# A change to a kernel

A Trainium2 kernel in raw Bass. Each change is traced through the code before it is run; then its result is given, and at the end why.

## The inputs

From the reference program:

~~~python
D_MODEL = 1024
BATCH = 1
SEQ = 256
DEPTH = 2
HEAD_DIM = 128
N_MEM_TOK = 256
MEM_HEADS = 4
MEM_W = MEM_HEADS * HEAD_DIM
A_GROUPS = ((128, 1), (512, 4), (2048, 16))
N_A_GROUPS = len(A_GROUPS)
A_HEADS = 8
A_W = A_HEADS * HEAD_DIM
B_Q_HEADS = 8
B_KV_HEADS = 2
B_GROUP = B_Q_HEADS // B_KV_HEADS
B_W = B_Q_HEADS * HEAD_DIM
B_KV_W = B_KV_HEADS * HEAD_DIM
MIX_W = A_W
BRANCH_W = MIX_W + MEM_W
IN_A = 3 * N_A_GROUPS * A_W + MEM_W + BRANCH_W
IN_B = B_W + 2 * B_KV_W + MEM_W + BRANCH_W
ROPE_THETA = 500000.0
ROT_DIM_A = HEAD_DIM // 4
AXIAL_THETA = 10000.0
GRID_W = 64
Q_BLOCK = 128
EPS = 1e-6
N_A = (DEPTH + 1) // 2
N_B = DEPTH // 2
HEAD_DIM_2 = 64
ROPE_THETA_2 = 10000.0
A_KV_HEADS = 2
A_WINDOW = 128
B_HEADS = 4
IDX_HEADS = 4
IDX_DIM = 64
IDX_TOPK_MAX = 256
IDX_W_SCALE = (IDX_HEADS * IDX_DIM) ** -0.5
C_HEADS = 4
C_NOPE = 64
C_ROPE = 32
C_V = 64
C_Q_RANK = 256
C_KV_RANK = 128
A_Q = A_HEADS * HEAD_DIM_2
A_KV = A_KV_HEADS * HEAD_DIM_2
B_KV = HEAD_DIM_2
def setup_inputs(seed=0):
    out = dict(first_inputs(seed))
    for name, value in second_inputs(seed + 1).items():
        if name != "x":
            out[name + "_2"] = value
    return out
def setup_inputs(seed=0):
    import zlib
    import numpy as np
    out = dict(_drawn_inputs(seed))
    spreads = {}
    factors = {'norm_g': 3.528,
     'mem_norm_g': 8.0,
     'mem_qn_g': 8.0,
     'mem_kn_g': 7.062,
     'qn_a': 8.0,
     'kn_a': 8.0,
     'qn_b': 8.0,
     'kn_b': 8.0,
     'attn_sinks_2': 22.945,
     'c_q_norm_g_2': 8.0,
     'c_kv_norm_g_2': 8.0}
    for name, (base, spread) in spreads.items():
        noise = np.random.default_rng([zlib.crc32(name.encode()), seed]).standard_normal(out[name].shape)
        drawn = base * np.exp(spread * noise) if base else spread * noise
        out[name] = __import__('jax').numpy.asarray(drawn.astype(out[name].dtype))
    for name, factor in factors.items():
        out[name] = (out[name] * factor).astype(out[name].dtype)
    return out
~~~

## The kernel

This version passes the check below. Parts that the changes do not touch are left out, as marked.

~~~python
TOK, D, P = 256, 1024, 128
BIG = 1e30
MARK = -3e38
def constants():
    import numpy as np
    f = np.float32
    parts, cols, at = ([], []), {}, [0, 0]
    def put(name, a, n=0):
        a = np.ascontiguousarray(a, dtype=f).reshape(P, -1)
        cols[name] = (at[n], at[n] + a.shape[1])
        at[n] += a.shape[1]
        parts[n].append(a)
# ... lines 13 to 45 left out
    table("R", angles(pos, 32, 10000.0, True), 32, 1)
# ... lines 47 to 85 left out
def program(nc, t, out, cols, keep):
# ... lines 87 to 121 left out
    qkv_set = [sb(f"qkv{s}", P, 3, 2, 512) for s in range(2)]
    qkv = [[q[:, n, :, :] for n in range(3)] for q in qkv_set]
# ... lines 124 to 166 left out
    QC, KVC, KF = qkv[0]
# ... lines 168 to 187 left out
    xs = [sb(f"xs{n}", P, 2, D, at=(f"qkv{n}", 0), dt=F32R) for n in range(2)]
# ... lines 189 to 191 left out
    ys = [[sb(f"ys{g}{n}", P, D, at=(f"qkv{n}", 4096 * g) if g < 3 else ("arena", 4096 * n), dt=F32R) for n in range(2)] for g in range(4)]
# ... lines 193 to 202 left out
    ROWS = [("qa0", "qa1", "qa2"), ("ka0", "ka1", "ka2"), ("qb",), ("kb",), ("mq0", "mq1"), ("mk0", "mk1"), ("rb",)]
# ... lines 204 to 213 left out
    def R(name):
        a, b = row_at[name]
        return rows[:, a:b]
# ... lines 217 to 239 left out
    cols_slab("mk0", t["w_mem_kv"][0], 0, 512)
# ... lines 241 to 249 left out
    for n in OUT_ORDER:
        slab(f"o0{n}", 1024, by_rows(t["w_out"][0], 4 * n))
# ... lines 252 to 259 left out
    for n in OUT_ORDER_1:
        slab(f"o1{n}", 1024, by_rows(t["w_out"][1], 4 * n))
# ... lines 262 to 310 left out
    def write(pe, act, dve, pool, sp, branch):
# ... lines 312 to 375 left out
        pe_ahead, pe_to, pe_upto = move(pe, pe_step)
        act_ahead, act_to, act_upto = move(act, act_step)
        dve_ahead, dve_to, dve_upto = move(dve, dve_step)
# ... lines 379 to 387 left out
        def to_heads(name, lhs, ready, dst, key=None):
# ... lines 389 to 444 left out
        def pe_out_step(name, x, w, q):
            label = name[:2]
            order = {"o0": OUT_ORDER, "o1": OUT_ORDER_1}.get(label, [0, 1])
# ... lines 448 to 458 left out
                        mm.then_inc(w_used, 1)
                        done["out", label, 1, 1] = (w_used, q + 1)
                    elif k == steps - 1:
                        mm.then_inc(*pe.did("out", label, i, n))
            if k == steps - 1:
                turn["proj"] = 2
        def pe_out_last_two(label, meanwhile):
            q = pe.q
            pe.q += 2
            k = 10 if label[0] == "o" else 6
            y = y_chunks(label, k, 2)
            for i in range(2):
                for d in range(2):
                    meanwhile(i, d)
                    w = quarter_parts(q + d)
                    pe.wait_ge((w_low, q + d + 1), at("yT", label, k) if label[0] == "o" else at("yT", label, k, i))
                    for n in range(2):
                        mm = mm3(banks[2 * i + n].t[:, :], [z[:, d, i * P:(i + 1) * P] for z in y], [z[:, 0, n * 512:(n + 1) * 512] for z in w], False, d == 1)
                        if i == 1 and n == 1:
                            mm.then_inc(w_used, 1)
                        elif d == 1:
# ... lines 480 to 488 stand in the diff
                    dve.e.scalar_tensor_tensor(x, x, 1.0, banks[2 * i + n].t[:, :], MUL, ADD).then_inc(*dve.did("added", label, i, n))
        def att_bank(event, free):
            turn["att"] = (turn["att"] + 1) % 4
            b = bank_of[event] = banks[4 + turn["att"]]
            pe.wait_ge(b.free)
            b.free = free
            return b
        def pe_flip(key, src, n, ready, taken="act"):
            for j0 in range(0, n, 2):
                k = min(2, n - j0)
                b = att_bank((*key, j0), at(*key, j0))
                pe.wait_ge(*ready)
                for j in range(j0, j0 + k):
                    for i in range(2):
                        o = b.t[:, (j - j0) * TOK + i * P:(j - j0) * TOK + (i + 1) * P]
                        tr = pe.e.transpose(o, src(i, j), ident)
                tr.then_inc(*pe.did("turned", *key, j0))
        def flipped(key, j0, n):
            return bank_of[(*key, j0)].t[:, 0:min(2, n - j0) * TOK].rearrange("p (j n) -> p j n", n=TOK)
        def act_flip(key, n, dst):
            for j0 in range(0, n, 2):
                act.wait_ge(at("turned", *key, j0))
                act.e.activation(dst[:, j0:min(n, j0 + 2), :], flipped(key, j0, n), COPY).then_inc(*act.did(*key, j0))
        def act_flip_high(key, n, dst, gain=None, meanwhile=nothing):
            for j0 in range(0, n, 2):
# ... lines 514 to 516 left out
                if gain is None:
                    act.e.activation(dst[:, j0:j0 + 2, :], o, COPY).then_inc(*act.did("high", *key, j0))
                else:
                    for j in range(2):
                        act.e.activation(dst[:, j0 + j, :], o[:, j, :], COPY, scale=gain[:, j0 + j:j0 + j + 1]).then_inc(*act.did("high", *key, j0))
        def dve_flip_low(key, n, dst, gain=None, meanwhile=nothing):
            for j0 in range(0, n, 2):
# ... lines 524 to 526 left out
                if gain is None:
                    dve.e.tensor_tensor(dst[1][:, j0:j0 + 2, :], o, dst[0][:, j0:j0 + 2, :].bitcast(F32), SUB).then_inc(*dve.did(*key, j0))
                else:
                    for j in range(2):
                        dve.e.scalar_tensor_tensor(dst[1][:, j0 + j, :], o[:, j, :], gain[:, j0 + j:j0 + j + 1],
# ... lines 532 to 537 left out
        def dve_root(key, ss, n, scale, eps, r=None):
# ... lines 539 to 543 left out
            dve.follow().tensor_tensor(a, a, y, MUL).then_inc(*dve.did())
            dve.follow().scalar_tensor_tensor(r, a, 1.5, y, ADD, MUL).then_inc(*dve.did("scale", *key))
            return r
        def act_rows_norm(key, src, sq, *ready):
            ss = small(2, "ss", *key)
            for i in range(2):
                act.wait_ge(ready[min(i, len(ready) - 1)])
                act.e.activation(sq[:, i, :], src[:, i, :], SQUARE, accum_out=ss[:, i:i + 1]).then_inc(*act.did("sum", *key))
            act_root(key, ss, 2, 1.0 / D, "eps6")
        def factor(key):
            a = 2 * ["mem", "x"].index(key[0]) + 4 * key[1]
            return factors[:, a:a + 2]
        def dve_rows_factor(key):
            dve.wait_ge(at("sum", *key))
            dve_root(key, small(2, "ss", *key), 2, 1.0 / D, "eps6", factor(key))
        def pe_head_norm(rope=True):
            pe_ahead(3 if rope else 2)
        def act_head_norm(key, buf, ready, free, n=4, rope=True, off=0):
            w = n * P
            act.wait_ge(ready, *free)
            act.e.activation(T0[:, :, 0:w], buf[:, :, off:off + w], SQUARE).then_inc(*act.did("squares", *key))
# ... lines 565 to 571 stand in the diff
            dve_ahead(1)
            ss = small(2 * n, "ss", *key)
            dve.wait_ge(at("squares", *key))
            dve.follow().tensor_reduce(ss.rearrange("p (t h) -> p t h", t=2), sq.rearrange("p t (h d) -> p t h d", d=P), AX, ADD).then_inc(*dve.did("sum", *key))
            r = dve_root(key, ss, 2 * n, 1.0 / P, "eps6")
# ... lines 577 to 582 stand in the diff
            s = T0[:, :, 0:n * 2 * half].rearrange("p t (h d) -> p t h d", h=n)
            for x in range(2):
                dve.follow().tensor_tensor(
                    s[:, :, :, x * half:(x + 1) * half], v[:, :, :, (1 - x) * half:(2 - x) * half],
                    bc(TS[half][idx][:, :, x * half:(x + 1) * half].unsqueeze(2), [P, 2, n, half]), MUL).then_inc(*dve.did())
            dve_ahead(1)
            dve.follow().tensor_tensor(v, v, bc(TA[:, idx, :, :].unsqueeze(2), [P, 2, n, P]), MUL).then_inc(*dve.did())
            r32 = v[:, :, :, 0:2 * half]
            dve.follow().tensor_tensor(r32, r32, s, ADD).then_inc(*dve.did("heads", *key))
        def dve_tables(idx, c, s, half, gains):
            dve.wait_ge((d_const, 16), (d_rows, 112))
            for n, gname in enumerate(gains):
                g = R(gname)
                dve.follow().tensor_tensor(TA[:, idx + n, :, :], K(c, 2), bc(g.unsqueeze(1), [P, 2, P]), MUL).then_inc(*dve.did())
                for x in range(2):
                    dve.follow().tensor_tensor(
                        TS[half][idx + n][:, :, x * half:(x + 1) * half], K(s, 2)[:, :, x * half:(x + 1) * half],
                        bc(g[:, (1 - x) * half:(2 - x) * half].unsqueeze(1), [P, 2, half]), MUL).then_inc(*dve.did("tables", c))
        class Unit:
            def __init__(self, name, i, nk, qh, kh, vh, dv, scale, mask, mx, den, emit, ready, v_ready, sink=None, k0=0, n_banks=None, all_by_act=False):
                self.name, self.i, self.nk, self.qh, self.kh, self.vh, self.dv, self.scale, self.mask = name, i, nk, qh, kh, vh, dv, scale, mask
# ... lines 604 to 688 left out
        def pe_run(units, between, behind_scores=nothing):
            for n, u in enumerate(units):
                pe_scores(u)
                behind_scores(n)
                if n:
                    pe_turn(units[n - 1])
                between(2 * n)
                if n:
                    pe_values(units[n - 1])
                between(2 * n + 1)
            pe_turn(units[-1])
            between(2 * len(units))
            pe_values(units[-1])
        def act_run(units, between, behind_scores=nothing):
            for n, u in enumerate(units):
                behind_scores(n)
                if n:
                    act_turn(units[n - 1])
# ... lines 707 to 709 left out
            act_turn(units[-1])
            between(2 * len(units))
        def dve_run(units, between, behind_scores=nothing):
            for n, u in enumerate(units):
                if n:
                    dve_turn(units[n - 1])
                dve_max(u)
                dve_sink(u)
                behind_scores(n)
                between(2 * n)
                if n:
                    units[n - 1].emit(units[n - 1])
                between(2 * n + 1)
            dve_turn(units[-1])
            between(2 * len(units))
            units[-1].emit(units[-1])
        def act_silu(name, step, *free):
            n = int(name[2])
            g, o = G[:, :, n * 512:(n + 1) * 512], T0[:, :, 512:1024]
            if step == 0:
                act.wait_ge(*free)
                act.wait_ge(kept(name))
                act.e.activation(o, g, EXP, scale=-1.0).then_inc(*act.did("sigmoid", name, 0))
            else:
                act.wait_ge(at("sigmoid", name, step - 1))
                if step == 1:
                    act.e.activation(o, o, LN, bias=1.0).then_inc(*act.did("sigmoid", name, 1))
                else:
                    act.e.activation(o, o, EXP, scale=-1.0).then_inc(*act.did("sigmoid", name, 2))
        def dve_silu(name):
            n = int(name[2])
            g, o = G[:, :, n * 512:(n + 1) * 512], T0[:, :, 512:1024]
            dve.wait_ge(at("sigmoid", name, 2))
            dve.follow().tensor_tensor(g, g, o, MUL).then_inc(*dve.did("silu", name))
# ... lines 744 to 746 left out
        def pe_flip_y(label, a, n, src, *ready):
            for j0 in range(0, n, 2):
                b = att_bank(("yT", label, a + j0), at("yT", label, a + j0))
                pe.wait_ge(*ready)
                for j in range(j0, j0 + 2):
                    for i in range(2):
                        o = b.t[:, (j - j0) * TOK:(j - j0 + 1) * TOK]
                        if label == "o0":
# ... lines 755 to 761 left out
        def act_flip_y(label, a, n):
            for j0 in range(a, a + n, 2):
                (high, _), o = y_columns(label, j0)
                act.wait_ge(at("turned", "yT", label, j0))
                act.e.activation(high, o, COPY).then_inc(*act.did("high", "yT", label, j0))
        def dve_flip_y(label, a, n):
            for j0 in range(a, a + n, 2):
                (high, low), o = y_columns(label, j0)
                dve.wait_ge(at("high", "yT", label, j0))
                dve.e.tensor_tensor(low, o, high.bitcast(F32), SUB).then_inc(*dve.did("yT", label, j0))
# ... lines 772 to 788 left out
        def dve_gated(label, n):
            c = slice(n * 512, (n + 1) * 512)
            dve.follow().tensor_tensor(Y[:, :, c], Y[:, :, c], G[:, :, c], MUL).then_inc(*dve.did("gated", label, n))
        def gate_dst(n):
            return lambda i: G[:, i, n * 512:(n + 1) * 512]
        for n, dst in (("mk0", qkv[1][1]), ("mv0", mV)):
            to_heads(n, mhT, lambda kk, i: at("mhT", 0, kk - kk % 2), lambda i, dst=dst: dst[:, i, :], ("mem", 0))
        for n, dst in (("mk1", qkv[1][1]), ("mv1", mV)):
# ... lines 797 to 799 left out
        for u in range(6):
            for n in range(3):
                from_h(f"a{u}{n}", "A", lambda i, u=u, n=n: qkv[u % 2][n][:, i, :])
        from_h("mq0", "A", lambda i: qkv[0][0][:, i, :])
        from_h("mq1", "B", lambda i: qkv[1][0][:, i, :])
        from_h("bkv", "B", lambda i: qkv[0][2][:, i, :])
        for n in range(2):
            from_h(f"bq{n}", "B", lambda i, n=n: qkv[0][n][:, i, :])
# ... lines 808 to 810 left out
        kvb = qkv[0][2]
        def few(n):
            return mx1[:, n % 4, :], den1[:, n % 4, :]
        def group_emit(hb, g, i):
            def emit(u):
# ... lines 816 to 821 left out
                else:
# ... lines 823 to 825 left out
                    dve.follow().tensor_tensor(Y[:, i, hb * 512:(hb + 1) * 512], oG[:, 0, i, :], oG[:, 1, i, :], ADD).then_inc(*dve.did("gated", "o0", hb))
            return emit
        def group_units(u):
            hb, g = UN[u]
            v = qkv[u % 2][2]
# ... lines 831 to 833 left out
        def mem_units(l):
            return [Unit(("mem", l, i), i, 2, lambda s: qTm[l][:, s, :], lambda s: mKT[:, s, :], lambda s, kt: mV[:, kt, s * P:(s + 1) * P], P, SC, None,
                         *few(i), dve_normalized(Y[:, i, 1024:1536].rearrange("p (h d) -> p h d", h=4), P),
                         [at("qTm", l, 2), at("mKT", l, 2)], [kept(f"mv{l}")]) for i in range(2)]
# ... lines 838 to 842 left out
        def chunk(buf, off=0):
            return lambda i, j: buf[:, i, off + j * P:off + (j + 1) * P]
# ... lines 845 to 872 left out
            act.e.dma_start(const[:, keep:keep + t["const2"].shape[1]], t["const2"]).then_inc(d_late, 16)
            act.e.dma_start(wr[:, :, :], t["w_router_2"].rearrange("(k p) n -> p k n", p=P)).then_inc(d_late, 16)
        def act_load_ln(l, n, *free):
            act.wait_ge(*free)
            for x, w in enumerate("gb"):
                act.e.dma_start(lnw[:, x, :], t[f"ln{n}_{w}_2"][l].unsqueeze(0).to_broadcast([P, D])).then_inc(d_ln, 16)
        def ln_loaded(l, n):
            return d_ln, 32 * (2 * l + n)
        def act_load_u(l, *free):
            act.wait_ge(*free)
            act.e.dma_start(wuq[:, :, :], t["w_uq_2"][l].rearrange("(k p) n -> p k n", p=P)).then_inc(d_u, 16)
            act.e.dma_start(wukv[:, :], t["w_ukv_2"][l]).then_inc(d_u, 16)
        LINE = [("a12", "g00"), ("a22", "g01"), ("a32", None), ("a42", None), ("a52", "g02"), (None, None)]
        def pe_layer_a():
            pe.wait_ge((d_id, 64))
            b = att_bank(("gains",), at("gcol"))
            pe.e.transpose(b.t[:, 0:48], grow[:, :], ident[0:48, 0:48]).then_inc(*pe.did("gains"))
            pe_flip(("mhT", 0), chunk(M0), 8, [(d_mem[0], 16), (d_mem[1], 16)])
            pe_upto("mv0")
            pe_ahead(2)
            pe_ahead(4)
# ... lines 894 to 900 stand in the diff
                first, more = LINE[u]
                if first:
                    pe_upto(first)
                pe_head_norm()
                if u == 5:
                    pe_ahead(1)
                    pe_gated("o0", 0, OUT_ORDER)
                    pe_upto("o00", 4)
                    pe_ahead(2)
                else:
                    pe_head_norm()
                pe_flip(("qT", u), chunk(qkv[u % 2][0]), 4, [at("heads", "q", u)])
                pe_ahead(2 if u == 5 else 3)
                pe_flip(("kT", u), chunk(qkv[u % 2][1]), 4, [at("heads", "k", u)])
                units = group_units(u)
                if more:
                    pe_upto(more)
                if u == 4:
                    pe_to("mq0")
                    pe_head_norm(rope=False)
                    def between(n):
                        if n == 1:
                            pe_flip(("qTm", 0), chunk(qkv[0][0]), 4, [at("heads", "mq", 0)])
                        pe_ahead(1 - n % 2)
                    pe_run(units + mem_units(0), between)
                    pe_to("a52")
# ... lines 927 to 933 stand in the diff
                else:
                    pe_run(units, lambda n: pe_ahead(1 - n % 2))
                    pe_to(first)
        def act_layer_a():
            act.wait_ge(at("gains"))
            act.e.activation(gcol[:, :], bank_of["gains",].t[:, 0:48], COPY).then_inc(*act.did("gcol"))
            act.wait_ge(at("gcol"))
            act_flip_high(("mhT", 0), 8, mhT[0], gcol[:, 16:24], lambda j0: act_cut(j0 // 2))
            act_rows_norm(("mem", 0), M0, M1, (d_mem[0], 16), (d_mem[1], 16))
            act_upto("mv0")
            act_ahead(2)
            act_rows_norm(("x", 0), T0, M1, (d_x0, 64))
            act_ahead(4)
# ... lines 947 to 953 stand in the diff
            for u in range(6):
                first, more = LINE[u]
                if first:
# ... lines 957 to 974 stand in the diff
                    act_upto(more)
                if u == 4:
                    act_to("mq0")
                    act_head_norm(("mq", 0), qkv[0][0], kept("mq0"), [t0_free], rope=False)
                    t0_free = at("heads", "mq", 0)
                    def between(n):
                        if n == 1:
                            act_flip(("qTm", 0), 4, qTm[0])
                        act_ahead(1 - n % 2)
                    act_run(units + mem_units(0), between)
                    act_to("a52")
                elif u == 5:
                    act_flip_y("o0", 4, 4)
                    act_upto("o00", 8)
                    def between(n):
                        if n in (0, 2):
                            act_shares(n // 2)
                        act_ahead(1 - n % 2)
                    act_run(units, between)
                    act_ahead(1)
                    act_flip_y("o0", 8, 4)
                    act_upto("o00", 12)
                else:
                    def between(n, u=u):
                        act_ahead(1 - n % 2)
                        if u in (1, 2) and n < 3:
                            act_silu(f"g0{u - 1}", n, at("silu", "g00") if u == 2 else None)
                        if u == 2 and n == 2:
                            act_mix(0)
                    act_run(units, between)
                    act_to(first)
        def dve_layer_a():
            dve.wait_ge((d_id, 64))
            dve.e.tensor_copy(identR[:, :], ident).then_inc(*dve.did())
            dve.e.tensor_scalar(zeroR[:, :], ident[:, 0:1], 0.0, None, MUL).then_inc(*dve.did("identR"))
            dve.wait_ge(at("gcol"))
            dve_flip_low(("mhT", 0), 8, mhT, gcol[:, 16:24], lambda j0: dve_cut(j0 // 2))
            dve_rows_factor(("mem", 0))
            dve_upto("mv0")
            dve_ahead(2)
            dve_rows_factor(("x", 0))
# ... lines 1016 to 1024 stand in the diff
            for u in range(6):
                first, more = LINE[u]
                hb, g = UN[u]
                dve.wait_ge((d_const, 16), masked)
                if g:
                    dve.follow().tensor_copy(maskR[:, 0, 0:P], K(f"mA{g}")).then_inc(*dve.did("mask", u))
                else:
                    dve.follow().tensor_copy(maskR[:, :, :], K("mA0", 2)).then_inc(*dve.did("mask", u))
                masked = at("scores", ("A", u, 1), 0 if g else 1)
                if first:
                    dve_upto(first)
                dve_head_norm(("q", u), qkv[u % 2][0], idx=2 * g, half=16)
                if u == 5:
# ... lines 1038 to 1043 stand in the diff
                    dve_upto(more)
# ... lines 1045 to 1055 stand in the diff
                        if n in (0, 2):
                            dve_tile_shares(n // 2)
                        dve_ahead(1 - n % 2)
                    dve_run(units, between)
                    dve_ahead(1)
                    dve_flip_y("o0", 8, 4)
                    dve_upto("o00", 12)
# ... lines 1063 to 1068 stand in the diff
                            dve_shares(0)
                            dve_shared(0, 0, range(5))
                        if u == 3 and n == 1:
                            dve_shared(0, 1, range(2))
                        if u == 3 and n == 4:
                            dve_shared(0, 1, range(2, 5))
                    dve_run(units, between)
                    dve_to(first)
        def mix_e3(hb):
            return small(24, "e3", hb)
        def act_mix(hb):
            act.wait_ge(at("below", hb))
            act.e.activation(mix_e3(hb), mix_e3(hb), EXP, scale=SC).then_inc(*act.did("weights", hb))
        def dve_shares(hb):
            M, SS = small(8, "M", hb), small(8, "SS", hb)
            e3 = mix_e3(hb).rearrange("p (g n) -> p g n", g=3)
            m3 = mxA[:, :, :, :].rearrange("p g t h -> p g (t h)")
            d3 = denA[:, :, :, :].rearrange("p g t h -> p g (t h)")
            dve.wait_ge(at("exp", ("A", 3 * hb + 2, 1), 1))
            dve.follow().tensor_tensor(M, m3[:, 0, :], m3[:, 1, :], MAX).then_inc(*dve.did())
            dve.follow().tensor_tensor(M, M, m3[:, 2, :], MAX).then_inc(*dve.did())
            dve.follow().tensor_tensor(e3, m3, bc(M.unsqueeze(1), [P, 3, 8]), SUB).then_inc(*dve.did("below", hb))
# ... lines 1091 to 1096 left out
        def dve_shared(hb, i, steps):
# ... lines 1098 to 1110 left out
            if 4 in steps and late:
                dve.follow().tensor_tensor(oG[:, 0, i, :], oG[:, 0, i, :], oG[:, 2, i, :], ADD).then_inc(*dve.did())
                dve.follow().tensor_tensor(Y[:, i, 0:512], oG[:, 0, i, :], gate, MUL).then_inc(*dve.did("gated", "o0", 0))
# ... lines 1114 to 1142 left out
        def pe_layer_b():
# ... lines 1144 to 1148 left out
            pe_ahead(3)
            pe_flip(("hT", "B"), chunk(X), 8, [at("added", "o0", 1, 1)])
# ... lines 1151 to 1153 left out
            pe_ahead(2)
            pe_flip(("mKT", 1), chunk(qkv[1][1]), 4, [at("heads", "mk", 1)])
            pe_to("mq1")
            pe_head_norm(rope=False)
            pe_ahead(2)
            pe_flip(("qTm", 1), chunk(qkv[1][0]), 4, [at("heads", "mq", 1)])
            pe_ahead(1)
# ... lines 1161 to 1164 left out
            pe_ahead(3)
            pe_flip(("kTB",), chunk(kvb), 2, [at("heads", "kB")])
            pe_flip(("qTB", 0), chunk(qkv[0][0]), 4, [at("heads", "qB", 0)])
            def between(n):
                pe_ahead(1)
# ... lines 1170 to 1172 left out
                if n == 5:
                    pe_flip(("qTB", 1), chunk(qkv[0][1]), 4, [at("heads", "qB", 1)])
                if n == 7:
                    pe_gated("o1", 2, OUT_ORDER_1)
                    pe_ahead(1)
# ... lines 1178 to 1180 left out
                if n == 11:
                    pe_gated("o1", 0, OUT_ORDER_1)
                    pe_upto("o12", 8)
            pe_run(mem_units(1) + pair_units(), between)
            pe_ahead(2)
            pe_gated("o1", 1, OUT_ORDER_1)
            while pe.q < end("o11") - 2:
                pe_step()
            pe_out_last_two("o1", lambda i, d: pe_flip_x(0, 0, X, [at("added", "o1", 0, c) for c in range(2)]) if (i, d) == (1, 1) else None)
        def act_layer_b():
# ... lines 1191 to 1194 left out
            act_to("o01")
            act_upto("mv1")
            act_rows_norm(("x", 1), X, T0, at("added", "o0", 1, 1))
            act_ahead(3)
            act_flip_high(("hT", "B"), 8, hT[0], gcol[:, 8:16])
            act_upto("g11")
            act_to("mk1")
            act_head_norm(("mk", 1), qkv[1][1], kept("mk1"), [at("hT", "B", 6)], rope=False)
            act_ahead(2)
            act_flip(("mKT", 1), 4, mKT)
            act_to("mq1")
            act_head_norm(("mq", 1), qkv[1][0], kept("mq1"), [at("heads", "mk", 1)], rope=False)
            act_ahead(2)
            act_flip(("qTm", 1), 4, qTm[1])
            act_ahead(1)
            act_to("bkv")
            act_head_norm(("kB",), kvb, kept("bkv"), [at("heads", "mq", 1)], n=2)
            act_to("bq0")
            act_head_norm(("qB", 0), qkv[0][0], kept("bq0"), [at("heads", "kB")])
            act_ahead(3)
            act_flip(("kTB",), 2, kT)
# ... lines 1216 to 1221 stand in the diff
                    act_head_norm(("qB", 1), qkv[0][1], kept("bq1"), [at("heads", "qB", 0)])
                if n == 2:
                    act_silu("g12", 0)
                    act_silu("g12", 1)
                if n == 3:
# ... lines 1227 to 1241 stand in the diff
                    act_silu("g11", 1)
                if n == 11:
                    act_flip_y("o1", 4, 4)
                    act_upto("o12", 8)
                    act_silu("g11", 2)
            units = mem_units(1) + pair_units()
            act_run(units, between)
            act_ahead(2)
            act_load_ln(0, 1, at("heads", "qB", 1))
            act_load_u(0, at("values", units[-1].name))
            act_flip_y("o1", 8, 4)
            act_to("o11")
        def dve_layer_b():
            dve_rows_factor(("mem", 1))
            dve_tables(0, "cB", "sB", 64, ["qb", "kb"])
            while dve.q < start("o00") + 10:
                dve_step()
            dve_flip_low(("mhT", 1), 8, mhT, gcol[:, 24:32])
            dve_out("o0")
            dve_to("o01")
            dve_upto("mv1")
            dve_rows_factor(("x", 1))
            dve_ahead(3)
            dve_flip_low(("hT", "B"), 8, hT, gcol[:, 8:16])
            dve_upto("g11")
            dve_to("mk1")
            dve_head_norm(("mk", 1), qkv[1][1], gain=R("mk1"))
            dve_ahead(2)
            dve_to("mq1")
            dve_head_norm(("mq", 1), qkv[1][0], gain=R("mq1"))
            dve_ahead(2)
            dve_ahead(1)
            dve_to("bkv")
            dve_head_norm(("kB",), kvb, n=2, idx=1, half=64)
            dve_to("bq0")
            dve_head_norm(("qB", 0), qkv[0][0], idx=0, half=64)
            dve_ahead(3)
# ... lines 1279 to 1284 stand in the diff
                    dve_head_norm(("qB", 1), qkv[0][1], idx=0, half=64)
                if n == 5:
# ... lines 1287 to 1293 stand in the diff
                if n == 9:
                    dve_silu("g10")
                    dve_gated("o1", 0)
                if n == 11:
                    dve_flip_y("o1", 4, 4)
                    dve_upto("o12", 8)
                if n == 12:
                    dve_silu("g11")
            dve_run(mem_units(1) + pair_units(), between)
            dve_gated("o1", 1)
# ... lines 1304 to 1310 stand in the diff
        def heads(buf, a, n):
            return buf[:, :, a:a + 64 * n].rearrange("p t (h d) -> p t h d", d=64)
        def in_two(row):
            return [row[:, c * 512:(c + 1) * 512] for c in range(2)]
        def dve_added(i, key, ready, sums_in=None):
            sums, mean = small(2, "sums", i, *key), small(1, "mean", i, *key)
            for c, x in enumerate(in_two(X[:, i, :])):
                dve.wait_ge(ready[c])
                dve.e.scalar_tensor_tensor(x, x, ALPHA, (sums_in or banks[2 * i:2 * i + 2])[c].t[:, :], MUL, ADD, accum_out=sums[:, c:c + 1]).then_inc(*dve.did("added", *key, i, c))
            dve.follow().tensor_scalar(mean, sums[:, 0:1], sums[:, 1:2], -1.0 / D, ADD, MUL).then_inc(*dve.did("mean", i, *key))
        def dve_middle(i, key, ln):
            dve.wait_ge(at("mean", i, *key), ln)
            for c, x in enumerate(in_two(X[:, i, :])):
                dve.e.scalar_tensor_tensor(in_two(middle[i])[c], x, small(1, "mean", i, *key), lnw[:, 0, c * 512:(c + 1) * 512], ADD, MUL).then_inc(
                    *dve.did("middle", *key, i, c))
        def dve_row_scale(i, key):
            dve.wait_ge(at("sum", "ln", i, *key))
            dve_root(("ln", i, *key), small(1, "ss", i, *key), 1, 1.0 / D, "eps5")
        def dve_scaled(i, key):
            r = small(1, "r", "ln", i, *key)
            dve.wait_ge(at("scale", "ln", i, *key))
# ... lines 1332 to 1355 left out
        def dve_flip_x(i, name):
            for j0 in (0, 4):
                dve.wait_ge(at("high", "xT", name, i, j0))
                dve.e.tensor_tensor(hT[1][:, j0:j0 + 4, i * P:(i + 1) * P], bank_of["xT", name, i, j0].t[:, :].rearrange("p (j n) -> p j n", j=4),
                                    hT[0][:, j0:j0 + 4, i * P:(i + 1) * P].bitcast(F32), SUB).then_inc(*dve.did("xT", name, i, j0))
# ... lines 1361 to 1392 left out
        def mix_units(l):
# ... lines 1394 to 1396 left out
            windowed = [Unit(("W", l, x, i), i, i + 1, lambda s, x=x: qT[64 * x:64 * x + 64, s, :], lambda s, x=x: kT[64 * x:64 * x + 64, 0, :],
# ... lines 1398 to 1400 left out
                             sink=R(f"sink{l}")[:, 4 * x:4 * x + 4], all_by_act=True) for x in range(2) for i in range(2)]
# ... lines 1402 to 1406 left out
        def pe_mix_layer(l):
# ... lines 1408 to 1410 left out
            second = [at("added", "o1", 1, c) if l == 0 else (second_normed, c + 1) for c in range(2)]
# ... lines 1412 to 1421 left out
            pe_ahead(3)
# ... lines 1423 to 1441 left out
            pe_ahead(2)
# ... lines 1443 to 1445 left out
            pe_ahead(1)
            pe_scores(index[0], "relu")
            pe_ahead(1)
# ... lines 1449 to 1461 left out
            def between(n):
                pe_ahead(1)
                if n == 3:
                    pe_flip(("qT3", l), chunk(HR), 4, [at("queries", l)])
            pe_run(latent, between)
# ... lines 1467 to 1475 left out
            def between(n):
                if n == 12:
                    last_outputs(0)
                if n % 2 == 0 and n:
                    pe_ahead(1)
# ... lines 1481 to 1483 left out
            pe_run(others, between, behind_scores)
# ... lines 1485 to 1511 left out
        def act_mix_layer(l):
# ... lines 1513 to 1528 left out
            act_ahead(1)
            for n, w in ((0, 256), (1, 128)):
                act_root(("c", l, n), small(4, "ss4", l)[:, 2 * n:2 * n + 2], 2, 1.0 / w, "eps6")
            act_ahead(2)
# ... lines 1533 to 1539 left out
            act_ahead(2)
# ... lines 1541 to 1549 left out
            act_ahead(1)
            relu(index[0])
            act_ahead(1)
# ... lines 1553 to 1559 left out
            def between(n):
                act_ahead(1)
# ... lines 1562 to 1565 left out
            act_flip_y(f"p{l}", 0, 2)
            act_upto(f"p{l}0", 2)
            def behind_scores(n):
                if n in OUT_AT:
                    act_flip_y(f"p{l}", OUT_AT[n][2], 2)
                    act_upto(f"p{l}0", OUT_AT[n][2] + 2)
            def between(n):
                if n == 12:
                    act_flip_y_tile(f"p{l}", 6, 0)
                if n % 2 == 0 and n:
                    act_ahead(1)
                if n == 5:
                    act_flip(("qS", l), 2, qI)
                    act_flip(("kS", l), 1, kI)
            act_run(others, between, behind_scores)
            act_flip_y_tile(f"p{l}", 6, 1)
            act_to(f"p{l}1")
            for i in range(2):
                act_add_and_norm(i, (f"p{l}",))
                for j0 in (0, 4):
                    act.wait_ge(at("turned", "xT", ("router", l), i, j0))
                    act.e.activation(xT[:, j0:j0 + 4, i * P:(i + 1) * P], bank_of["xT", ("router", l), i, j0].t[:, :].rearrange("p (j n) -> p j n", j=4),
                                     COPY).then_inc(*act.did("xT", ("router", l), i, j0))
            act.wait_ge(at("logits", l, 1))
            act.e.activation(small(32, "n32", 0, l), small(32, "n32", 0, l), EXP, scale=-1.0).then_inc(*act.did("scores", l))
            for i in range(2):
                act.wait_ge(at("x", f"p{l}", i, 1))
                act.e.activation(xs[0][:, i, :], X[:, i, :], COPY).then_inc(*act.did("xs_high", l, i))
                act_cut(start(f"gu{l}0") + 2)
# ... lines 1595 to 1602 stand in the diff
            if l == 0:
                dve.wait_ge(at("scores", ("A", 5, 1), 0), (d_late, 32))
            dve.follow().tensor_copy(maskR[:, :, :], K("mW", 2)).then_inc(*dve.did("maskW", l))
            dve.follow().tensor_copy(maskC[:, :, :], K("mC", 2)).then_inc(*dve.did("maskC", l))
            dve_to(f"h{l}0")
            dve_ahead(1)
            roots = []
            for n, w in ((0, 256), (1, 128)):
                dve.wait_ge(at("sum", "c", l, n))
                roots.append(dve_root(("c", l, n), small(4, "ss4", l)[:, 2 * n:2 * n + 2], 2, 1.0 / w, "eps6"))
            dve.wait_ge((d_rows, 160))
            for i in range(2):
                for a, w, r, g in ((1476, 256, roots[0], "cq"), (1732, 128, roots[1], "ck")):
                    dve.follow().scalar_tensor_tensor(H2[:, i, a:a + w], H2[:, i, a:a + w], r[:, i:i + 1], R(f"{g}{l}"), MUL, MUL).then_inc(*dve.did("latent", l))
            dve_ahead(2)
            dve_to(f"h{l}1")
            dve_upto(f"h{l}3")
            dve.wait_ge(kept(f"h{l}1"), (d_late, 32))
            dve_rotate(heads(H2, 1152, 5), heads(HR, 1024, 5), 5, 64, "cH", "sH")
            dve.follow().tensor_copy(HR[:, :, 1344:1408], HR[:, :, 1280:1344]).then_inc(*dve.did("index", l))
            dve.follow().tensor_scalar(wi.rearrange("p (t h) -> p t h", t=2), H2[:, :, 1472:1476], 0.0625, None, MUL).then_inc(*dve.did())
            dve_ahead(2)
# ... lines 1625 to 1657 left out
            dve_ahead(1)
            index_scores(index[0])
            best(0, 2)
            dve_ahead(1)
            queries(0)
            latent, others = mix_units(l)
            def between(n):
# ... lines 1665 to 1668 left out
                dve_ahead(1)
# ... lines 1670 to 1676 left out
            dve_run(latent, between)
            dve_flip_y(f"p{l}", 0, 2)
            dve_upto(f"p{l}0", 2)
            def behind_scores(n):
                if n in OUT_AT:
                    dve_flip_y(f"p{l}", OUT_AT[n][2], 2)
# ... lines 1683 to 1692 left out
            def between(n):
                if n == 12:
                    dve_flip_y_tile(f"p{l}", 6, 0)
                if n % 2 == 1 and n > 1 or n == 12:
                    dve_ahead(1)
            dve_run(others, between, behind_scores)
# ... lines 1699 to 1713 left out
        def dve_route(l):
# ... lines 1715 to 1725 left out
            dve.follow().tensor_tensor(v32[1], v32[0], bc(R("rb").unsqueeze(1), [P, 2, 16]), ADD).then_inc(*dve.did())
# ... lines 1727 to 1852 left out
        def dve_all(l):
# ... lines 1854 to 1856 left out
            for i in range(2):
                dve_flip_x(i, ("again", l))
# ... lines 1859 to 1921 left out
        def pe_few(l):
# ... lines 1923 to 1949 left out
            def down(e):
                g, x = e // 4, e % 2
                for k_ in range(2):
                    w = pe_quarter()
                    pe.wait_ge(at(*way, "gh", e))
                    for n in range(2):
# ... lines 1956 to 1962 left out
                        if e == 15 and k_ == 1 and n == 0:
                            mm.then_inc(*pe.did(*way, "first half", e))
# ... lines 1965 to 2020 left out
        def act_few(l):
# ... lines 2022 to 2034 left out
            def down(e):
                go(1)
                go(1)
                if e % 4 == 3:
                    g = e // 4
                    act.wait_ge(at(*way, "gathered", 1, 7))
                    for n in range(2):
                        act.wait_ge(at(*way, "first half", e) if e == 15 and n == 0 else at(*way, "down", e))
# ... lines 2043 to 2183 left out
~~~

## The check

Each version is built for the chip and then run in the instruction-level simulator with its race detector on. The run must end, and the outputs must be finite and agree with the reference within bounds. A version can fail by a data race, a semaphore race, a deadlock, NaN or inf, wrong values, a read of memory that it has not written, or a refusal by the build. The simulator fills memory that was never written with NaN and refuses most reads of bytes that still belong to an earlier tile. The race detector takes semaphore waits and drains, with what follows from them, as order. Queue order serves between TensorE's matmuls and transposes, except in the row-tile case below; on another engine it does not order a compute instruction's write after an earlier compute instruction's read, whatever the distance. It also counts as data races, when nothing orders them, two engines on one PSUM bank and 32-partition quadrant, reads included; two matmuls from different row tiles of one tiling mode into one bank and quadrant; and two Pool instructions in which different Q7 cores both read or both write the same 16 partitions, the cores being counted from each operand's start partition. A wait on an engine's compute instruction covers its earlier compute instructions. Most reads of SBUF or PSUM bytes last written under another tensor's name are refused, padding included.

## Change 1, to the kernel above

~~~diff
--- before.py
+++ after.py
@@ -480,9 +480,9 @@
                             mm.then_inc(*pe.did("out", label, i, n))
             done["out", label, 1, 1] = (w_used, q + 2)
             turn["proj"] = 2
-        def dve_out(label):
+        def dve_out(label, tiles=range(2)):
             dve.wait_ge((d_x, 16))
-            for i in range(2):
+            for i in tiles:
                 for n in range(2):
                     x = X[:, i, n * 512:(n + 1) * 512]
                     dve.wait_ge(at("out", label, i, n))
@@ -565,7 +565,7 @@
             act_ahead(1)
             act_root(key, small(2 * n, "ss", *key), 2 * n, 1.0 / P, "eps6")
             act_ahead(2 if rope else 1)
-        def dve_head_norm(key, buf, n=4, gain=None, idx=None, half=None, off=0):
+        def dve_head_norm(key, buf, n=4, gain=None, idx=None, half=None, off=0, amid=None):
             w = n * P
             v = buf[:, :, off:off + w].rearrange("p t (h d) -> p t h d", d=P)
             sq = T0[:, :, 0:w]
@@ -577,6 +577,8 @@
             dve_ahead(1)
             dve.follow().tensor_tensor(v, v, bc(r.rearrange("p (t h) -> p t h", t=2).unsqueeze(3), [P, 2, n, P]), MUL).then_inc(*dve.did())
             if gain is not None:
+                if amid:
+                    amid()
                 dve.wait_ge((d_rows, 112))
                 dve.follow().tensor_tensor(v, v, bc(gain.unsqueeze(1).unsqueeze(1), [P, 2, n, P]), MUL).then_inc(*dve.did("heads", *key))
                 return
@@ -894,7 +896,7 @@
             pe_flip(("hT", "A"), chunk(T0), 8, [(d_x0, 64)])
             pe_upto("a02")
             pe_head_norm(rope=False)
-            pe_ahead(2)
+            pe_ahead(4)
             pe_flip(("mKT", 0), chunk(qkv[1][1]), 4, [at("heads", "mk", 0)])
             pe_to("a02")
             for u in range(6):
@@ -927,7 +929,7 @@
                 elif u == 5:
                     pe_gated("o0", 2, OUT_ORDER)
                     pe_upto("o00", 8)
-                    pe_run(units, lambda n: pe_ahead(1 - n % 2))
+                    pe_run(units, lambda n: pe_ahead(1 if n in (0, 2, 3) else 0))
                     pe_ahead(1)
                     pe_gated("o0", 1, OUT_ORDER)
                     pe_upto("o00", 12)
@@ -947,7 +949,7 @@
             act_flip_high(("hT", "A"), 8, hT[0], gcol[:, 0:8])
             act_upto("a02")
             act_head_norm(("mk", 0), qkv[1][1], kept("mk0"), [at("hT", "A", 6)], rope=False)
-            act_ahead(2)
+            act_ahead(4)
             act_flip(("mKT", 0), 4, mKT)
             act_to("a02")
             t0_free = at("heads", "mk", 0)
@@ -957,18 +959,18 @@
                     act_upto(first)
                 act_head_norm(("q", u), qkv[u % 2][0], kept(f"a{u}0"), [t0_free])
                 if u == 5:
+                    act_ahead(1)
                     act_flip_y("o0", 0, 4)
                     act_upto("o00", 4)
                 act_head_norm(("k", u), qkv[u % 2][1], kept(f"a{u}1"), [at("heads", "q", u)])
                 t0_free = at("heads", "k", u)
                 if u == 5:
                     act_silu("g02", 0, at("silu", "g01"))
+                    act_silu("g02", 1)
                 act_flip(("qT", u), 4, qT)
                 if u == 5:
-                    act_silu("g02", 1)
+                    act_silu("g02", 2)
                 act_ahead(2 if u == 5 else 3)
-                if u == 5:
-                    act_silu("g02", 2)
                 act_flip(("kT", u), 4, kT)
                 units = group_units(u)
                 if more:
@@ -1016,9 +1018,9 @@
             dve_ahead(4)
             dve_flip_low(("hT", "A"), 8, hT, gcol[:, 0:8])
             dve_upto("a02")
-            dve_head_norm(("mk", 0), qkv[1][1], gain=R("mk0"))
-            dve_ahead(2)
-            dve_tables(0, "cA", "sA", 16, ["qa0", "ka0", "qa1", "ka1", "qa2", "ka2"])
+            dve_head_norm(("mk", 0), qkv[1][1], gain=R("mk0"), amid=lambda: dve_ahead(1))
+            dve_ahead(1)
+            dve_tables(0, "cA", "sA", 16, ["qa0", "ka0"])
             while dve.q < end("a02"):
                 dve_step()
             masked = None
@@ -1038,6 +1040,9 @@
                     dve_flip_y("o0", 0, 4)
                     dve_upto("o00", 4)
                 dve_head_norm(("k", u), qkv[u % 2][1], idx=2 * g + 1, half=16)
+                if u == 5:
+                    dve_silu("g02")
+                    dve_gated("o0", 2)
                 dve_ahead(2 if u == 5 else 3)
                 units = group_units(u)
                 if more:
@@ -1045,11 +1050,10 @@
                 if u == 4:
                     dve_to("mq0")
                     dve_head_norm(("mq", 0), qkv[0][0], gain=R("mq0"))
-                    dve_run(units + mem_units(0), lambda n: dve_ahead(1 - n % 2))
+                    both_kinds = units + mem_units(0)
+                    dve_run(both_kinds, lambda n: dve_ahead(1 if n % 2 or n == 2 * len(both_kinds) else 0))
                     dve_to("a52")
                 elif u == 5:
-                    dve_silu("g02")
-                    dve_gated("o0", 2)
                     dve_flip_y("o0", 4, 4)
                     dve_upto("o00", 8)
                     def between(n):
@@ -1063,6 +1067,8 @@
                 else:
                     def between(n, u=u):
                         dve_ahead(1 - n % 2)
+                        if u == 2 and n == 3:
+                            dve_ahead(1)
                         if u in (1, 2) and n == 3:
                             dve_silu(f"g0{u - 1}")
                         if u == 2 and n == 2:
@@ -1216,6 +1222,8 @@
             act_flip(("qTB", 0), 4, qT)
             act_late_loads()
             def between(n):
+                if n == 6:
+                    act_flip_y("o1", 0, 4)
                 act_ahead(1)
                 if n == 1:
                     act_to("bq1")
@@ -1227,15 +1235,14 @@
                     act_silu("g12", 2)
                 if n == 5:
                     act_flip(("qTB", 1), 4, qT2)
-                if n == 6:
+                if n == 7:
+                    act_ahead(1)
+                if n == 8:
                     act_silu("g10", 0, at("silu", "g12"))
-                if n == 7:
-                    act_flip_y("o1", 0, 4)
-                    act_ahead(1)
-                    act_silu("g10", 1)
-                if n == 8:
                     act_to("g11")
                     act_upto("o12", 4)
+                    act_silu("g10", 1)
+                if n == 9:
                     act_silu("g10", 2)
                 if n == 10:
                     act_silu("g11", 0, at("silu", "g10"))
@@ -1279,6 +1286,8 @@
             def between(n):
                 if n % 2 == 0 and 0 < n < 12:
                     return
+                if n == 7:
+                    dve_flip_y("o1", 0, 4)
                 dve_ahead(1 if n in (0, 1, 9, 12) else 2)
                 if n == 1:
                     dve_to("bq1")
@@ -1287,7 +1296,6 @@
                     dve_silu("g12")
                     dve_gated("o1", 2)
                 if n == 7:
-                    dve_flip_y("o1", 0, 4)
                     dve_ahead(1)
                     dve_to("g11")
                     dve_upto("o12", 4)
@@ -1304,7 +1312,9 @@
             dve_ahead(2)
             dve_flip_y("o1", 8, 4)
             dve_to("o11")
-            dve_out("o1")
+            dve_out("o1", [0])
+            dve_flip_x(0, 0)
+            dve_out("o1", [1])
         for l in range(2):
             for n, (a, b) in enumerate(SPLITS):
                 to_heads(f"h{l}{n}", hT, lambda kk, i, l=l: (first_turned, kk // 4 + 1) if l and not i else at("xT", l, i, kk - kk % 4), lambda i, a=a, b=b: H2[:, i, a:b])
@@ -1595,8 +1605,6 @@
             act_load_ln(l, 2, at("x", f"p{l}", 1, 1))
             act_cut(start(f"gu{l}0") + NQ - 1)
         def dve_mix_layer(l):
-            if l == 0:
-                dve_flip_x(0, 0)
             dve_cut(start(f"h{l}0") + 4)
             dve_flip_x(1, l)
             dve_upto(f"h{l}1")
~~~

### Trace

1. The diff, hunk by hunk:
 - `dve_out` gains `tiles`; it touches X and projection banks 2*i+n.
 - `dve_head_norm` gains `amid`, called between the factor multiply and the gain multiply on `v`.
 - PE layer A: `pe_ahead(2)` becomes `pe_ahead(4)` before the `mKT` flip, and the u=5 `between` takes steps at n in (0, 2, 3).
 - ACT layer A: `act_ahead(4)` before the `mKT` flip; at u=5 a new `act_ahead(1)`, with the `g02` silu steps earlier (T0 columns 512:1024, G).
 - DVE layer A setup: `amid` runs one step, then one more step; `dve_tables` for "cA" takes two gains instead of six (TA, TS[16]).
 - DVE u=5: `dve_silu("g02")` and `dve_gated("o0", 2)` move ahead of the steps; u=4 and u=2 step at other points.
 - ACT and DVE layer B: `flip_y("o1", 0, 4)` and the `g10` silu steps move.
 - DVE end of layer B: `dve_out` is split around `dve_flip_x(0, 0)`, which leaves `dve_mix_layer`.

2. `dve_out(label, tiles)`: the default `range(2)` keeps `dve_out("o0")` as it was. `[0]` then `[1]` gives the same (i, n) sequence, (0,0), (0,1), (1,0), (1,1), with `dve.wait_ge((d_x, 16))` repeated. That wait is already satisfied the second time. The call form closes.

3. Does `dve_flip_x(0, 0)` between the halves make a cycle? PE runs `pe_flip_x(0, 0, X, [at("added", "o1", 0, c) ...])` at (i, d) == (1, 1), and those events come from `dve_out("o1", [0])`. ACT then writes the high part, which `dve.wait_ge(at("high", "xT", name, i, j0))` needs. None of the printed waits needs `dve_out("o1", [1])`, whose banks PE fills after the flip. ACT's own flip lines are left out, so only the printed part of the chain is free of a cycle.

4. `amid` with mk0: the call is `dve_head_norm(("mk", 0), qkv[1][1], gain=R("mk0"), amid=lambda: dve_ahead(1))`. The gain is not None, so `amid()` runs after `tensor_tensor(v, v, bc(r...))`. The next multiply goes through `dve.follow()`. DVE steps here were 2 in the norm plus 2 after; they are now 3 plus 1, the same total of 4. PE and ACT go from 2+2 to 2+4. Can PE at its sixth step wait for a DVE step that sits behind something of PE's? After the norm DVE runs one step, the tables, and `while dve.q < end("a02")`, none of which names the `mKT` flip. The bodies of the steps are left out, so slot counts cannot be formed; the printed lines show no cycle.

5. `dve_tables(0, "cA", "sA", 16, ["qa0", "ka0"])`. The loop is `for n, gname in enumerate(gains)`, writing `TA[:, idx + n, :, :]` and `TS[half][idx + n]`. With idx 0 and six gains it wrote rows 0 to 5. With two gains n is 0 and 1: TA rows 0 and 1, TS[16] rows 0 and 1. Who writes rows 2 to 5 now?

6. The readers: `dve_head_norm(("q", u), qkv[u % 2][0], idx=2 * g, half=16)` and the k call with `idx=2 * g + 1`, where `hb, g = UN[u]`. The definition of UN is left out, but the printed lines show that g is not always 0: `if g:` selects `K(f"mA{g}")`, and mixing takes `m3[:, 0, :]`, `m3[:, 1, :]` and `m3[:, 2, :]` over three groups. `dve_shares` waits on `("A", 3 * hb + 2, 1)`, which fits three units per half. The former gains list, qa0 to ka2, gives one pair per g. So units with g = 1 read rows 2 and 3, and units with g = 2 read rows 4 and 5.

7. Is there a later call that fills them? All of `dve_layer_a` is printed once the diff's hunks are put in. Setup calls `dve_tables` once; the body of `for u in range(6)` holds masks, norms, silu, gated, steps and shares, and no table call. The hunk at u=2 adds only `dve_ahead(1)`. The other printed call, `dve_tables(0, "cB", "sB", 64, ["qb", "kb"])`, runs in layer B, after all six units, and writes TA rows 0 and 1 and TS[64]. The step body behind `dve_ahead` is unseen, but no hunk adds a table to it, and the six-gain list was previously made here.

8. First reach, taking g = 1 at u = 1: the q norm evaluates `bc(TS[half][idx][:, :, x * half:(x + 1) * half]...)` with idx = 2, so the first bad read is `TS[16][2]`, columns 0:16, followed by `TA[:, 2, :, :]`. Neither has a writer before this. Whether those bytes are fresh or once belonged to another tensor, the read is of bytes never written under this name. Had it been let through, NaN would spread into q, the scores and Y.

9. The silu moves. In ACT, steps 0 and 1 of `g02` precede `act_flip(("qT", 5))` and step 2 follows it. Each step waits on the previous one through `at("sigmoid", name, step - 1)`. `dve_silu("g02")` waits for step 2, which needs `heads q` by way of PE's flip; DVE issued that earlier. T0 columns 512:1024 are outside `T0[:, :, 0:w]` with w = 512. This closes.

10. Layer B: DVE flips `o1` 0..4 at n = 7 before its steps, and ACT flips at n = 6 before its step. The high part still precedes the low through `at("high", "yT", label, j0)`. The body of PE's `pe_gated` is left out, so no finding is taken from it.

11. Ranking: the absent tables for groups 1 and 2 are met in layer A, at the first unit with g above 0, on every schedule, since no writer exists. The possible ordering concerns in steps 3, 4 and 10 are not shown to fail. The forecast is a read of never-written TS and TA rows, ahead of any NaN in an output.

Verdict before the run: it reads memory that it has not written, or goes out of bounds (chance of passing: 4 in 100).

### Result

The version read memory that it had not written, or went out of bounds.

~~~text
RuntimeError: Attempt to read data for sbuf tensor TS_69 (id: 26) accessed memory that's uninitialized
~~~

## Trying a fix

Steps 5 to 8 found it: `TS_69` is likely the `TS[16]` row at `idx` 2, unwritten since the gains list was cut. A repair must supply rows 2 to 5 between unit 0 and unit 1; unit 0's `between` does, keeping the short setup.

~~~diff
--- before.py
+++ after.py
@@ -1068,4 +1068,6 @@
                     def between(n, u=u):
                         dve_ahead(1 - n % 2)
+                        if u == 0 and n == 1:
+                            dve_tables(2, "cA", "sA", 16, ["qa1", "ka1", "qa2", "ka2"])
                         if u == 2 and n == 3:
                             dve_ahead(1)
~~~

The four gains fill rows 2 to 5 of `TA` and `TS[16]` before any norm of unit 1, and the multiplies go through `dve.follow()`. Their DMA waits were met in setup, so no new wait is added. `UN[0]` is taken to be group 0. The larger doubt is the moved steps in layers A and B, whose order the first fault hid. Chance of passing: 77 in 100.

The patched version passed the check.

The patched version passed, so filling indices 2 to 5 in unit 0's `between` closes the fault, and the doubt about the moved steps is settled for the simulator; the patched version was not run on a chip. It cures the fault: the missing products are computed. The four multiplied gains are two q and k pairs, and both sit behind unit 0. The sentence that a repair must supply rows 2 to 5 between unit 0 and unit 1 was too strict: each row only has to be written before its first read. If the left-out `UN` gives unit 1 group 1, the group 2 pair could wait for unit 1's `between`. That `UN[0]` is group 0 was a guess at a left-out line; the pass bears it out, since the norms of unit 0 run before the added call. No hunk was tested alone.

## Why change 1 failed

The rule comes from the check: most reads of memory that was not written are refused, and these reads by VectorE's multiplies are among them. Before the change, the six-gain call in the setup protected these reads, since it wrote every index that `2 * g` and `2 * g + 1` reach before the loop over units began. A chip would rotate those heads with leftover bytes and give wrong results; this follows from the code and was not run.

The trace in hindsight. The forecast was right, and steps 5 to 8 decided it. Step 6 inferred the range of g from `if g:` and the three-way mix, and step 8 took g = 1 at u = 1. The patched version agrees with both but does not show at which unit each group comes, since it fills all four remaining indices before unit 1. Steps 3, 4 and 10 rested partly on left-out lines of the step bodies and flips. The patched version keeps those moves, the split `dve_out` and the shifted steps included, and passes the check, so their open doubts are settled for the simulator only.

To carry over. When a setup call that fills a table from a list is shortened so that the work can be spread out, list every index that later reads use and find the call that writes each one before its first read.
